# A change to a kernel

A Trainium2 kernel in raw Bass for eight cores. Each change is traced through the code before it is run; then its result is given, and at the end why.

## The inputs

From the reference program:

~~~python
D_MODEL = 1024
BATCH = 8
SEQ = 2048
DEPTH = 4
DEC_BATCH = 128
DEC_SEQ = 1
N_MIXERS = 2
N_POOL_LAYERS = (DEPTH + 1) // 2
N_GMLP_LAYERS = DEPTH // 2
POOL_WINDOWS = (2, 4, 8, 16)
POOL_GROUP = D_MODEL // len(POOL_WINDOWS)
POOL_BUF = max(POOL_WINDOWS) - 1
CHUNK = 128
GMLP_GROUPS = 8
GMLP_WIDTH = D_MODEL
GMLP_GC = GMLP_WIDTH // GMLP_GROUPS
D_FF = ((8 * D_MODEL // 3 + 255) // 256) * 256
EPS = 1e-6
def setup_inputs(seed: int = 0) -> dict:
    key = jax.random.key(seed)
    ks = jax.random.split(key, 24)
    D, F = D_MODEL, D_FF
    nrm = lambda k, shape, s: jax.random.normal(k, shape, jnp.float32) * s
    return {
        "x_prompt": nrm(ks[0], (BATCH, SEQ, D), 1.0),
        "x_sample": nrm(ks[1], (DEC_BATCH, DEC_SEQ, D), 1.0),
        "state_pool": nrm(ks[2], (N_POOL_LAYERS, DEC_BATCH, POOL_BUF, D), 1.0),
        "c_prompt": nrm(ks[3], (BATCH, D), 1.0),
        "c_sample": nrm(ks[4], (DEC_BATCH, D), 1.0),
        "w_ada": nrm(ks[5], (DEPTH, D, 6 * D), 0.5 * D ** -0.5),
        "b_ada": nrm(ks[6], (DEPTH, 6 * D), 0.02),
        "norm_mix": 1.0 + nrm(ks[7], (DEPTH, D), 0.05),
        "norm_ffn": 1.0 + nrm(ks[8], (DEPTH, D), 0.05),
        "norm_final": 1.0 + nrm(ks[9], (D,), 0.05),
        "pool_w_grp": nrm(ks[10], (N_POOL_LAYERS, len(POOL_WINDOWS), POOL_GROUP, POOL_GROUP), POOL_GROUP ** -0.5),
        "pool_scale": 1.0 + nrm(ks[11], (N_POOL_LAYERS, D), 0.1),
        "pool_w_out": nrm(ks[12], (N_POOL_LAYERS, D, D), D ** -0.5),
        "gmlp_w_in": nrm(ks[13], (N_GMLP_LAYERS, D, 2 * GMLP_WIDTH), D ** -0.5),
        "gmlp_ln_g": 1.0 + nrm(ks[14], (N_GMLP_LAYERS, GMLP_WIDTH), 0.05),
        "gmlp_ln_b": nrm(ks[15], (N_GMLP_LAYERS, GMLP_WIDTH), 0.02),
        "gmlp_w_s": nrm(ks[16], (N_GMLP_LAYERS, GMLP_GROUPS, CHUNK, CHUNK), CHUNK ** -0.5),
        "gmlp_b_s": 1.0 + nrm(ks[17], (N_GMLP_LAYERS, GMLP_GROUPS, CHUNK), 0.05),
        "gmlp_w_out": nrm(ks[18], (N_GMLP_LAYERS, GMLP_WIDTH, D), GMLP_WIDTH ** -0.5),
        "ffn_w_gate": nrm(ks[19], (DEPTH, D, F), D ** -0.5),
        "ffn_w_up": nrm(ks[20], (DEPTH, D, F), D ** -0.5),
        "ffn_w_down": nrm(ks[21], (DEPTH, F, D), F ** -0.5),
    }
~~~

## The kernel

This version passes the check below. Parts that the changes do not touch are left out, as marked.

~~~python
import dataclasses
from contextlib import ExitStack
from typing import Callable
import numpy as np
import concourse.bass as bass
import concourse.mybir as mybir
from concourse.bass_utils import run_bass_kernel_spmd
F32 = mybir.dt.float32
BF16 = mybir.dt.bfloat16
AF = mybir.ActivationFunctionType
ALU = mybir.AluOpType
D = 1024
FF = 2816
# ... lines 14 to 20 left out
class Signal:
# ... lines 22 to 24 left out
        self.after = {}
        self.known = False
    def up(self, *event, by=1):
        self.value += by
        self.after[event] = self.value
        return self.handle, by
    def at(self, *event):
        return self.handle, self.after[event] if self.known else 0
    def last(self):
        return self.handle, max(self.after.values(), default=0)
class Waits:
    def __init__(self, engine):
        self.engine = engine
        self.seen = {}
    def wait_ge(self, handle, value):
        if self.seen.get(handle.name, 0) < value:
            self.engine.wait_ge(handle, value)
            self.seen[handle.name] = value
# ... lines 43 to 47 left out
class Ring:
    def __init__(self, n):
        self.n = n
        self.next = 0
        self.place = {}
        self.owner = [None] * n
        self.freed = {}
        self.earlier = {}
        self.kept = set()
    def take(self, owner, freed, n=1, keep=False):
        if owner in self.place:
            return self.place[owner]
# ... lines 60 to 63 left out
        self.place[owner] = p
        before = []
        for q in range(n):
# ... lines 67 to 70 left out
            if keep:
                self.kept.add(p + q)
        self.earlier[owner] = before
        return p
    def drop(self, owner):
        self.kept.discard(self.place[owner])
# ... lines 77 to 79 left out
class Stages:
# ... lines 81 to 102 left out
    down: Callable = skip
# ... lines 104 to 108 left out
class Cfg:
    def __init__(self, SEQ=2048, DEPTH=4):
# ... lines 111 to 117 left out
        self.order = [self.SB] + list(range(self.SB))
# ... lines 119 to 124 left out
def cv_layout(DEPTH):
    NPOOL = (DEPTH + 1) // 2
    NG = max(DEPTH // 2, 1)
    segs = [("b_ada", DEPTH * 48), ("norm_mix", DEPTH * 8), ("norm_ffn", DEPTH * 8),
# ... lines 129 to 135 left out
def walk(p, cfg, plan):
    order, SB = cfg.order, cfg.SB
    ada = {"layer": 0, "next": 0}
    def load(tile):
        plan.get(tile)
# ... lines 141 to 143 left out
    def ada_pop(n=1):
        for _ in range(n):
            i, t = ada["layer"], ada["next"]
            if i >= cfg.DEPTH:
                return
            load(("ada", i, t))
            p.ada_tile(i, t)
            free(("ada", i, t))
# ... lines 152 to 155 left out
            ada["layer"], ada["next"] = (i + 1, 0) if t == 23 else (i, t + 1)
    def ada_need(i, m):
        while ada["layer"] < cfg.DEPTH and (ada["layer"], ada["next"]) <= (i, 4 * m + 3):
            ada_pop()
    def ada_ahead(i, n):
        if ada["layer"] <= i:
            ada_pop(n)
    def pipeline(stages, i):
        for step in range(len(order) + len(stages) - 1):
            if i is not None:
                ada_ahead(i, 2)
            for k, stage in enumerate(stages):
                if 0 <= step - k < len(order):
                    stage(order[step - k])
# ... lines 170 to 184 left out
    def outproj(i):
        def stage(b):
            if b == order[0]:
# ... lines 188 to 191 left out
            if b == order[-1]:
# ... lines 193 to 195 left out
    def pool(i):
        late = []
        def stage(b):
            if b == order[0]:
# ... lines 200 to 216 left out
            if b == order[-1]:
# ... lines 218 to 245 left out
    def down(i, gi):
        grp = cfg.ffn_groups[gi]
        def stage(b):
            if b == order[0]:
                ada_need(i, 5)
                for t in grp:
                    load(("down", i, t))
            p.down(i, gi, b)
            if b == order[-1]:
                for t in grp:
                    free(("down", i, t))
        return stage
    def ffn(i):
        for gi, grp in enumerate(cfg.ffn_groups):
# ... lines 260 to 266 left out
            if gi < len(cfg.ffn_groups) - 1:
                for b in order:
                    down(i, gi)(b)
                ada_ahead(i + 1, 1)
        return down(i, len(cfg.ffn_groups) - 1)
    def final(b):
        for tt in cfg.tiles(b) if cfg.blocks[b].n_p else ["s"]:
# ... lines 274 to 278 left out
    before = xload
# ... lines 280 to 296 left out
        before = ffn(i)
    pipeline([before, norm_a("fin"), final], None)
class Plan:
    def __init__(self, cfg, sg):
        self.cfg, self.sg = cfg, sg
# ... lines 302 to 306 left out
        self.before = {}
# ... lines 308 to 310 left out
    def get(self, tile):
        if tile not in self.slot:
            s = self.unused.pop(0)
            self.slot[tile] = s
            self.previous[tile] = self.holder.get(s)
            self.holder[s] = tile
    def put(self, tile):
        if tile not in self.ended:
            self.ended.add(tile)
            self.unused.append(self.slot[tile])
    def use(self, region, owner, signal, *event):
        if (region, owner) not in self.before:
            self.before[(region, owner)] = self.freed.get(region)
# ... lines 324 to 327 left out
    def xload(self, tt):
        if tt not in self.stage:
            self.stage[tt] = len(self.stage) % 2
        last = ("xin", tt, 0 if tt == "s" else 1)
        for region in (("R0a", "R0b"), ("R1",))[self.stage[tt]]:
            self.use(region, ("x", tt), self.sg.acc, *last)
# ... lines 334 to 339 left out
    def z(self, i, tt):
        last = ("mix", i, min(tt + 1, self.cfg.NTT - 1), 1)
        self.use(("R2a", "R2b", "R3")[tt % 3], ("z", i, tt), self.sg.acc, *last)
# ... lines 343 to 366 left out
        if tt not in self.out:
# ... lines 368 to 370 left out
class Signals:
    def __init__(self, nc, stack):
        def new(name):
            return Signal(stack.enter_context(nc.semaphore(name)))
        self.acc = new("acc")
# ... lines 376 to 379 left out
        self.slot_in = [new("slot_in%d" % s) for s in range(NSLOT)]
# ... lines 381 to 390 left out
        self.cond_new = new("cond_new")
# ... lines 392 to 394 left out
        self.h_new = new("h_new")
# ... lines 396 to 399 left out
        self.ones_new = new("ones_new")
        self.colv_new = new("colv_new")
        self.mod_new = new("mod_new")
        self.amod_new = new("amod_new")
        self.xv_new = new("xv_new")
# ... lines 405 to 421 left out
            s.value = 0
            s.known = True
    def every(self):
        return ([self.acc, self.sq_read, self.y_read, self.consts_in, self.pmat_in, self.scale_in, self.ws_in,
                 self.cb_in, self.out_hist, self.out_np, self.out_ns, self.out_v, self.cond_new, self.xa_new,
                 self.sq_new, self.rstd_new, self.h_new, self.za_new, self.ln_new, self.v_new, self.ya_new,
                 self.ones_new, self.colv_new, self.mod_new, self.amod_new, self.xv_new, self.x_new, self.gated,
                 self.t_new, self.hs_new, self.grp_scaled, self.zv_new, self.pl_new, self.row_new, self.ws_new,
                 self.stat_new, self.vn_new, self.wk_new, self.prod, self.y_new, self.yv_new]
                + self.slot_in + self.x_in + self.hist_in + self.out_y)
def last_read(cfg, tile):
# ... lines 433 to 439 stand in the diff
        "u": ("u", i, 2 * t + 1, end),
        "gate": ("gate", i, t, 1, end),
        "up": ("up", i, t, 1, end),
        "down": ("down", i, t // 4, end, 7),
    }[kind]
def build_program(cfg):
    SEQ, DEPTH, NTT, TOK = cfg.SEQ, cfg.DEPTH, cfg.NTT, cfg.TOK
    blocks, order, SB = cfg.blocks, cfg.order, cfg.SB
    NPOOL = (DEPTH + 1) // 2
    NG = max(DEPTH // 2, 1)
    nc = bass.Bass("TRN2", target_bir_lowering=False)
    def din(name, shape):
        return nc.dram_tensor(name, list(shape), F32, kind="ExternalInput").ap()
    def dout(name, shape):
        return nc.dram_tensor(name, list(shape), F32, kind="ExternalOutput").ap()
# ... lines 455 to 460 left out
    w_ada = din("w_ada", [DEPTH, D, 6 * D])
    b_ada = din("b_ada", [DEPTH, 6 * D])
    norm_mix = din("norm_mix", [DEPTH, D])
    norm_ffn = din("norm_ffn", [DEPTH, D])
# ... lines 465 to 476 left out
    ffn_w_down = din("ffn_w_down", [DEPTH, FF, D])
# ... lines 478 to 482 left out
    segs, cvoff, NCV = cv_layout(DEPTH)
    NCVT = (NCV + 127) // 128
    st = ExitStack()
    def sb(name, shape, dt):
        return st.enter_context(nc.sbuf_tensor(name, list(shape), dt))
    xT = sb("xT", [128, 8, TOK], F32)
    hT = sb("hT", [128, 8, TOK], BF16)
    wk = sb("wk", [128, 8, TOK], BF16)
    wsl = sb("wsl", [128, NSLOT, 2048], BF16)
    mod = sb("mod", [128, 2, 48, 17], F32)
    Amod = sb("Amod", [128, 2, 2, 8, 17], F32)
    colv = sb("colv", [128, NCVT * 128], F32)
    cstt = sb("cstt", [128, NCST], F32)
    ones_m = sb("ones_m", [128, 128], BF16)
    ones_1 = sb("ones_1", [128, 128], BF16)
    scT = sb("scT", [128, 8, 17], BF16)
    rstd = sb("rstd", [128, 2, 512], F32)
    tmp = sb("tmp", [128, 3, 512], F32)
    sq = sb("sq", [128, 3, 512], BF16)
    hs32 = sb("hs32", [128, 8, 16], F32)
    hlast = sb("hlast", [128, 8, 16], F32)
    t16 = sb("t16", [128, 8, 16], F32)
    t16b = sb("t16b", [128, 2, 16], F32)
    small = sb("small", [128, 64], F32)
    ws00 = sb("ws00", [128, 8], F32)
    bs0 = sb("bs0", [128, 8], F32)
    vnT = sb("vnT", [128, 8, 16], F32)
# ... lines 510 to 515 stand in the diff
    R1 = arena[:, 1056:2080]
    R2 = arena[:, 2112:3136]
    R3 = arena[:, 3168:3680]
    stage = [R0, R1]
    zt = [R2[:, 0:512].bitcast(BF16), R2[:, 512:1024].bitcast(BF16), R3.bitcast(BF16)]
    vt = [R2[:, 0:512].bitcast(BF16), R2[:, 512:1024].bitcast(BF16), arena[:, 0:512].bitcast(BF16)]
    wss = R0.rearrange("p (g s) -> p g s", g=8)
    WsT = R3.bitcast(BF16).rearrange("p (g t) -> p g t", g=8)
    hist = [wk[:, 6 + t, 0:2048].bitcast(F32) for t in range(2)]
    ident = cstt[:, 0:128]
    maskT = cstt[:, 128:256]
    sel = cstt[:, 320:352]
    E0 = cstt[:, 352:480]
    sg = Signals(nc, st)
    plan = Plan(cfg, sg)
    banks = Ring(8)
    sq_ring = Ring(3)
    tmp_ring = Ring(3)
    rstd_ring = Ring(2)
# ... lines 535 to 540 stand in the diff
        return wsl[:, plan.slot[tile], :].rearrange("p (j n) -> p j n", j=2)
    def wgroups(tile):
        return wsl[:, plan.slot[tile], :].rearrange("p (g k n) -> p g k n", g=4, k=2)
    def span(b):
        return slice(blocks[b].c0, blocks[b].c0 + blocks[b].n)
    def x_written(kind, c, b):
        if kind != "in":
            return [sg.x_new.at(kind, c, b)]
        past = []
        if blocks[b].n_p:
            past.append((sg.xa_new if c < 4 else sg.xv_new).at(cfg.tiles(b)[-1]))
        if blocks[b].sample:
# ... lines 553 to 557 left out
        i, wh = key
# ... lines 559 to 567 left out
    def tensor_program(pe):
        w = Waits(pe)
        def bank(owner, *freed, keep=False):
            p = banks.take(owner, freed, len(freed), keep)
            for signal, event in banks.earlier[owner]:
                w.wait_ge(*signal.at(*event))
            return p
        def weights(tile):
            w.wait_ge(*sg.slot_in[plan.slot[tile]].at(tile))
        def start():
            w.wait_ge(*sg.consts_in.last())
            for t in range(NCVT):
                n = min(128, NCV - t * 128)
                p = bank(("cv", t), (sg.colv_new, (t,)))
                pe.transpose(ps[:, p, 0:n], R3[0:n, t * 128:(t + 1) * 128], ident[0:n, 0:n]).then_inc(
                    *sg.acc.up("cv", t))
            p = bank(("cc",), (sg.cond_new, (0,)))
            for c in range(8):
# ... lines 586 to 601 stand in the diff
            if tt == "s":
                p = bank(("xin", tt, 0), (sg.xv_new, (tt,)))
                w.wait_ge(*sg.x_in[q].at(tt))
                for c in range(8):
                    ins = pe.transpose(ps[:, p, c * 16:(c + 1) * 16], stage[q][0:NS, c * 128:(c + 1) * 128],
                                       ident[0:NS, 0:NS])
                ins.then_inc(*sg.acc.up("xin", tt, 0))
                return
            p = bank(("xin", tt), (sg.xa_new, (tt,)), (sg.xv_new, (tt,)))
            w.wait_ge(*sg.x_in[q].at(tt))
            for half in range(2):
                for c in range(4):
                    ins = pe.transpose(ps[:, p + half, c * 128:(c + 1) * 128],
                                       stage[q][:, (4 * half + c) * 128:(4 * half + c + 1) * 128], ident)
                ins.then_inc(*sg.acc.up("xin", tt, half))
        def norm_a(key, b):
            n = blocks[b].n
            p = bank(("norm", key, b), (sg.rstd_new, (key, b, 0)), keep=True)
            w.wait_ge(*sg.ones_new.last())
            for c in range(8):
                q = sq_ring.place.get(("norm", key, b, c), 0)
                w.wait_ge(*sg.sq_new.at("norm", key, b, c))
                ins = pe.matmul(ps[:, p, 0:n], ones_m[:, :], sq[:, q, 0:n], start=c == 0, stop=c == 7)
# ... lines 625 to 627 left out
        def norm_b(i, wh, b):
            banks.drop(("norm", (i, wh), b))
        def row_out(owner, src, ready):
            p = bank(owner, (sg.row_new, owner), (sg.row_new, owner))
            w.wait_ge(*ready)
            for c in range(8):
                ins = pe.transpose(ps[0:16, p + c // 4, (c % 4) * 128:(c % 4 + 1) * 128], src[:, c, :], ident)
            ins.then_inc(*sg.acc.up(*owner))
        def pool_sample(i):
            tile = ("grp", i, 0)
            p = bank(("hist", i), (sg.pl_new, (i, 7)))
# ... lines 639 to 646 left out
            p = bank(("mix", i, "s"), (sg.wk_new, ("mix", i, "s")))
            weights(tile)
            w.wait_ge(*sg.grp_scaled.at(i, 1))
            w.wait_ge(*sg.pl_new.at(i, 7))
            for g in range(4):
                for oc in range(2):
                    ch = 2 * g + oc
                    for k in range(2):
                        ins = pe.matmul(ps[:, p, ch * 16:(ch + 1) * 16],
# ... lines 656 to 658 left out
        def pool_z(i, tt):
            tile = ("grp", i, 0)
            p = bank(("z", i, tt), (sg.za_new, (i, tt)), (sg.zv_new, (i, tt)))
            weights(tile)
            w.wait_ge(*sg.grp_scaled.at(i, 1))
            for g in range(4):
                w.wait_ge(*sg.h_new.at(i, 0, 2 * g + 1, h_tile(tt)))
# ... lines 666 to 671 left out
        def pool_mix(i, tt):
            z, zp = zt[tt % 3], zt[(tt - 1) % 3]
            w.wait_ge(*sg.pmat_in.last())
            for quad in range(2):
                p = bank(("mix", i, tt, quad), (sg.wk_new, ("mix", i, tt, quad)))
                w.wait_ge(*(sg.zv_new if quad else sg.za_new).at(i, tt))
                for ci in range(4):
                    c = 4 * quad + ci
                    wi = c // 2
                    kind = 0 if tt else 8
                    ins = pe.matmul(ps[:, p, ci * 128:(ci + 1) * 128], z[:, c * 128:(c + 1) * 128],
                                    pmat[:, (kind + wi) * 128:(kind + wi + 1) * 128], start=True, stop=tt == 0)
# ... lines 684 to 687 left out
        def pool_last(i):
            row_out(("np", i), hlast, sg.h_new.at("last", i, 7))
        def gmlp_prep(i):
            p = bank(("ws0", i), (sg.ws_new, (i, "w")))
            w.wait_ge(*sg.ws_in.at(i))
            pe.matmul(ps[:, p, 0:8], E0, R0[:, 0:1024:128], start=True, stop=True).then_inc(*sg.acc.up("ws0", i))
            for half in range(2):
                p = bank(("wst", i, half), (sg.ws_new, (i, "t", 4 * half + 3)))
# ... lines 696 to 698 left out
            for half in range(2):
                p = bank(("cb", i, half), (sg.ws_new, (i, "c", 4 * half + 3)))
# ... lines 701 to 705 left out
        def v_acc(i, tt, c0, npart):
            p = bank(("v", i, tt), (sg.v_new, (i, tt)), (sg.v_new, (i, tt)))
            for t in range(4):
                weights(("v", i, t))
                for k in range(8):
                    w.wait_ge(*sg.h_new.at(i, 0, k, h_tile(tt)))
                    ins = pe.matmul(ps[0:npart, p + t // 2, (t % 2) * 256:(t % 2 + 1) * 256],
                                    hT[:, k, c0:c0 + npart], wcols(("v", i, t))[:, k, :], start=k == 0, stop=k == 7)
# ... lines 714 to 717 left out
        def v_mix(i, tt):
            p = bank(("vmix", i, tt), (sg.wk_new, ("vmix", i, tt, 3)), (sg.wk_new, ("vmix", i, tt, 7)))
# ... lines 720 to 726 left out
        def v_sample(i):
            v_acc(i, "s", SEQ, NS)
            p = bank(("vz", i), (sg.vn_new, (i, 7)))
# ... lines 730 to 734 left out
        def u_tile(i, t):
            for oc2 in range(2):
                oc = 2 * t + oc2
                for b in order:
                    n = blocks[b].n
                    p = bank(("u", i, oc, b), (sg.prod, ("u", i, oc, b)))
                    weights(("u", i, t))
                    for k in range(8):
                        w.wait_ge(*sg.h_new.at(i, 0, k, b))
                        ins = pe.matmul(ps[:, p, 0:n], wcols(("u", i, t))[:, k, oc2 * 128:(oc2 + 1) * 128],
                                        hT[:, k, span(b)], start=k == 0, stop=k == 7)
                    ins.then_inc(*sg.acc.up("u", i, oc, b))
        def outproj(i, b):
            n = blocks[b].n
            for oc in range(8):
                tile = ("out", i, oc // 2)
                p = bank(("out", i, b, oc), (sg.x_new, (("mix", i), oc, b)))
                weights(tile)
                for k in range(8):
                    w.wait_ge(*mix_written(i, k, b))
                    ins = pe.matmul(ps[:, p, 0:n], wcols(tile)[:, k, (oc % 2) * 128:(oc % 2 + 1) * 128],
                                    wk[:, k, span(b)], start=k == 0, stop=k == 7)
                ins.then_inc(*sg.acc.up("out", i, b, oc))
        def gate_up(i, gi, t):
            for fc in range(2):
                for b in order:
                    n = blocks[b].n
                    pg = bank(("gate", i, t, fc, b), (sg.sq_new, ("silu", i, t, fc, b)))
                    weights(("gate", i, t))
                    for k in range(8):
                        w.wait_ge(*sg.h_new.at(i, 1, k, b))
                        ins = pe.matmul(ps[:, pg, 0:n], wcols(("gate", i, t))[:, k, fc * 128:(fc + 1) * 128],
                                        hT[:, k, span(b)], start=k == 0, stop=k == 7)
                    ins.then_inc(*sg.acc.up("gate", i, t, fc, b))
                    pu = bank(("up", i, t, fc, b), (sg.prod, ("ffn", i, t, fc, b)))
                    weights(("up", i, t))
                    for k in range(8):
                        ins = pe.matmul(ps[:, pu, 0:n], wcols(("up", i, t))[:, k, fc * 128:(fc + 1) * 128],
                                        hT[:, k, span(b)], start=k == 0, stop=k == 7)
                    ins.then_inc(*sg.acc.up("up", i, t, fc, b))
        def down(i, gi, b):
            grp = cfg.ffn_groups[gi]
            n, nk = blocks[b].n, 2 * len(grp)
            for oc in range(8):
                p = bank(("down", i, gi, b, oc), (sg.x_new, (("ffn", i, gi), oc, b)))
                for kk in range(nk):
                    tile = ("down", i, grp[kk // 2])
                    weights(tile)
                    w.wait_ge(*sg.prod.at("ffn", i, grp[kk // 2], kk % 2, b))
                    ins = pe.matmul(ps[:, p, 0:n], wrows(tile)[:, kk % 2, oc * 128:(oc + 1) * 128],
                                    wk[:, kk, span(b)], start=kk == 0, stop=kk == nk - 1)
                ins.then_inc(*sg.acc.up("down", i, gi, b, oc))
        def final(b):
            banks.drop(("norm", "fin", b))
            for tt in cfg.parts(b):
                npart = NS if tt == "s" else 128
                here = (sg.ya_new if plan.by_act(tt) else sg.yv_new, (tt,))
                p = bank(("y", tt), here, here)
                for c in range(8):
                    q = tmp_ring.place.get(("y", tt, c), 0)
# ... lines 795 to 800 left out
        walk(Stages(start=start, ada_tile=ada_tile, xload=xload, norm_a=norm_a, norm_b=norm_b,
                    pool_sample=pool_sample, pool_z=pool_z, pool_mix=pool_mix, pool_last=pool_last,
                    gmlp_prep=gmlp_prep, v_rows=v_rows, v_mix=v_mix, v_sample=v_sample, u_tile=u_tile,
                    outproj=outproj, gate_up=gate_up, down=down, final=final), cfg, plan)
    def scalar_program(act):
        w = Waits(act)
        def start():
            w.wait_ge(*sg.acc.at("cc"))
            p = banks.place.get(("cc",), 0)
            act.activation(out=scT[:, :, :], in_=ps[:, p, 0:136].rearrange("p (c n) -> p c n", c=8),
                           func=AF.Silu).then_inc(*sg.cond_new.up(0))
        def xload(tt):
            if tt == "s":
                return
            p = banks.place.get(("xin", tt), 0)
            w.wait_ge(*sg.acc.at("xin", tt, 0))
# ... lines 817 to 832 left out
        def norm_rstd(key, b, reader):
            n = blocks[b].n
            p = banks.place.get(("norm", key, b), 0)
# ... lines 836 to 839 left out
            w.wait_ge(*sg.ones_new.last())
            act.activation(out=rstd[:, r, 0:n], in_=ps[:, p, 0:n], func=AF.Ln, bias=epsc[:, :],
                           scale=1.0).then_inc(*sg.rstd_new.up(key, b, 0))
            w.wait_ge(*sg.rstd_new.at(key, b, 0))
            act.activation(out=rstd[:, r, 0:n], in_=rstd[:, r, 0:n], func=AF.Exp,
                           scale=-0.5).then_inc(*sg.rstd_new.up(key, b, 1))
        def norm_b(i, wh, b):
            blk = blocks[b]
            last = (sg.hs_new, (i, wh, 7)) if blk.sample else (sg.t_new, (i, wh, 7, b))
            norm_rstd((i, wh), b, last)
            for c in range(8):
                sh = mod[:, i % 2, 24 * wh + c, 0:1]
# ... lines 852 to 858 stand in the diff
                        if c == 0 and i >= 2:
                            w.wait_ge(*sg.acc.at("np", i - 2))
                        act.activation(out=hlast[:, c, :], in_=tmp[:, q, blk.n_p - 16:blk.n_p], func=AF.Identity,
                                       bias=sh, scale=1.0).then_inc(*sg.h_new.up("last", i, c))
                if blk.sample:
                    w.wait_ge(*sg.hs_new.at(i, wh, c))
                    act.copy(out=hT[:, c, SEQ:SEQ + NS], in_=hs32[:, c, :]).then_inc(*sg.h_new.up(i, wh, c, b))
        def pool_z(i, tt):
            p = banks.place.get(("z", i, tt), 0)
            for past in plan.earlier(("R2a", "R2b", "R3")[tt % 3], ("z", i, tt)):
                w.wait_ge(*past)
            w.wait_ge(*sg.acc.at("z", i, tt, 0))
            act.copy(out=zt[tt % 3][:, 0:512], in_=ps[:, p, :]).then_inc(*sg.za_new.up(i, tt))
        def ln_rstd(i, tt, npart, o):
            w.wait_ge(*sg.stat_new.at(i, tt, "mean"))
            w.wait_ge(*sg.ones_new.last())
# ... lines 875 to 879 left out
        def v_norm(i, tt, npart, out):
            o = 16 * plan.stats(tt)
            p = banks.place.get(("v", i, tt), 0)
# ... lines 883 to 898 left out
        def gate_up(i, gi, t):
            for fc in range(2):
                for b in order:
                    n = blocks[b].n
                    p = banks.place.get(("gate", i, t, fc, b), 0)
# ... lines 904 to 907 left out
        def final(b):
            last = cfg.parts(b)[-1]
            norm_rstd("fin", b, (sg.y_new, (last, 7)))
            for tt in cfg.parts(b):
                if plan.by_act(tt):
                    npart = NS if tt == "s" else 128
                    p = banks.place.get(("y", tt), 0)
                    q = plan.out[tt]
                    for region in (("R0a", "R0b"), ("R1",))[q]:
                        for past in plan.earlier(region, ("y", tt)):
                            w.wait_ge(*past)
                    w.wait_ge(*sg.acc.at("y", tt))
                    act.copy(out=stage[q][0:npart, :].rearrange("p (a n) -> p a n", a=2),
                             in_=ps[0:npart, p:p + 2, :]).then_inc(*sg.ya_new.up(tt))
        walk(Stages(start=start, xload=xload, norm_a=norm_a, norm_b=norm_b, pool_z=pool_z, v_rows=v_rows,
                    v_sample=v_sample, gate_up=gate_up, final=final), cfg, plan)
    def vector_program(dve):
        w = Waits(dve)
        def start():
# ... lines 927 to 952 stand in the diff
                p = banks.place.get(("xin", tt), 0)
                dve.tensor_copy(out=xT[:, :, SEQ:SEQ + NS],
                                in_=ps[:, p, 0:128].rearrange("p (c n) -> p c n", c=8)).then_inc(*sg.xv_new.up(tt))
            else:
                p = banks.place.get(("xin", tt), 0)
                dve.tensor_copy(out=xT[:, 4:8, tt * 128:(tt + 1) * 128],
                                in_=ps[:, p + 1, :].rearrange("p (c n) -> p c n", c=4)).then_inc(*sg.xv_new.up(tt))
        def tmp_slot(owner, *freed):
            q = tmp_ring.take(owner, freed)
            for signal, event in tmp_ring.earlier[owner]:
                w.wait_ge(*signal.at(*event))
            return q
        def norm_b(i, wh, b):
# ... lines 966 to 972 stand in the diff
                A = Amod[:, i % 2, wh, c, :]
                last_h = i % 2 == 0 and wh == 0 and blk.c0 + blk.n_p == SEQ
                read = (sg.h_new, ("last", i, c)) if last_h else (sg.h_new, (i, wh, c, b))
                if blk.sample:
                    read = (sg.hs_new, (i, wh, c))
                q = tmp_slot((i, wh, c, b), read)
                if blk.n_p:
                    dve.scalar_tensor_tensor(out=tmp[:, q, 0:blk.n_p], in0=xT[:, c, blk.c0:blk.c0 + blk.n_p],
                                             scalar=A[:, 0:1], in1=rstd[:, r, 0:blk.n_p], op0=ALU.mult,
                                             op1=ALU.mult).then_inc(*sg.t_new.up(i, wh, c, b))
                if blk.sample:
                    n_p = blk.n_p
                    dve.tensor_tensor(out=tmp[:, q, n_p:n_p + NS], in0=xT[:, c, SEQ:SEQ + NS],
                                      in1=rstd[:, r, n_p:n_p + NS], op=ALU.mult).then_inc(*sg.t_new.up(i, wh, c, "s1"))
                    w.wait_ge(*sg.t_new.at(i, wh, c, "s1"))
# ... lines 988 to 994 stand in the diff
                        w.wait_ge(*sg.acc.at("ns", i))
                    dve.tensor_tensor(out=hs32[:, c, :], in0=tmp[:, q, n_p:n_p + NS],
                                      in1=mod[:, i % 2, 24 * wh + c, 1:17],
                                      op=ALU.add).then_inc(*sg.hs_new.up(i, wh, c))
# ... lines 999 to 1005 stand in the diff
                                  op=ALU.mult).then_inc(*sg.gated.up(kind, oc, b))
                w.wait_ge(*sg.gated.at(kind, oc, b))
                dve.tensor_tensor(out=xT[:, oc, SEQ:SEQ + NS], in0=t16b[:, oc % 2, :], in1=xT[:, oc, SEQ:SEQ + NS],
                                  op=ALU.add).then_inc(*sg.x_new.up(kind, oc, b))
            else:
                dve.scalar_tensor_tensor(out=xT[:, oc, span(b)], in0=ps[:, p, 0:blk.n], scalar=g[:, 0:1],
                                         in1=xT[:, oc, span(b)], op0=ALU.mult,
                                         op1=ALU.add).then_inc(*sg.x_new.up(kind, oc, b))
        def outproj(i, b):
            for oc in range(8):
                w.wait_ge(*sg.acc.at("out", i, b, oc))
                for past in x_written(x_of_norm((i, 0)), oc, b):
                    w.wait_ge(*past)
                x_update(("mix", i), i, 2, b, oc, banks.place.get(("out", i, b, oc), 0))
        def down(i, gi, b):
            for oc in range(8):
                w.wait_ge(*sg.acc.at("down", i, gi, b, oc))
                for past in x_written(("ffn", i, gi - 1) if gi else ("mix", i), oc, b):
                    w.wait_ge(*past)
                x_update(("ffn", i, gi), i, 5, b, oc, banks.place.get(("down", i, gi, b, oc), 0))
        def pool_weights(i):
            w.wait_ge(*sg.slot_in[plan.slot[("grp", i, 0)]].at(("grp", i, 0)))
            w.wait_ge(*sg.scale_in.at(i))
            gv = wgroups(("grp", i, 0))
            for k in range(2):
                dve.tensor_tensor(out=gv[:, :, k, :], in0=gv[:, :, k, :], in1=R1.rearrange("p (g n) -> p g n", g=4),
                                  op=ALU.mult).then_inc(*sg.grp_scaled.up(i, k))
        def row_out(region, owner):
            row = {"R1": R1, "R0a": R0}[region]
            p = banks.place.get(owner, 0)
# ... lines 1036 to 1038 left out
            dve.tensor_copy(out=row[0:16, :].rearrange("p (a n) -> p a n", a=2),
                            in_=ps[0:16, p:p + 2, :]).then_inc(*sg.row_new.up(*owner))
        def pool_sample(i):
            p = banks.place.get(("hist", i), 0)
            w.wait_ge(*sg.acc.at("hist", i))
            w.wait_ge(*sg.hs_new.at(i, 0, 7))
            for c in range(8):
                win = WINDOWS[c // 2]
                dve.tensor_scalar(out=t16[:, c, :], in0=hs32[:, c, :], scalar1=1.0 / win - 1.0, scalar2=None,
                                  op0=ALU.mult).then_inc(*sg.pl_new.up(i, c, "t"))
                w.wait_ge(*sg.pl_new.at(i, c, "t"))
                dve.scalar_tensor_tensor(out=pl16[:, c, :], in0=ps[:, p, c * 16:(c + 1) * 16], scalar=1.0 / win,
                                         in1=t16[:, c, :], op0=ALU.mult, op1=ALU.add).then_inc(*sg.pl_new.up(i, c))
            row_out("R1", ("ns", i))
            w.wait_ge(*sg.acc.at("mix", i, "s"))
            dve.tensor_copy(out=wk[:, :, SEQ:SEQ + NS],
                            in_=ps[:, banks.place.get(("mix", i, "s"), 0), 0:128].rearrange(
                                "p (c n) -> p c n", c=8)).then_inc(*sg.wk_new.up("mix", i, "s"))
        def pool_z(i, tt):
            p = banks.place.get(("z", i, tt), 0)
# ... lines 1059 to 1062 left out
        def pool_mix(i, tt):
            for quad in range(2):
                p = banks.place.get(("mix", i, tt, quad), 0)
# ... lines 1066 to 1071 left out
        def gmlp_prep(i):
# ... lines 1073 to 1076 left out
            dve.tensor_copy(out=ws00[:, :], in_=ps[:, banks.place.get(("ws0", i), 0), 0:8]).then_inc(
# ... lines 1078 to 1080 left out
            w.wait_ge(*sg.consts_in.last())
            for g in range(8):
                p = banks.place.get(("wst", i, g // 4), 0)
                w.wait_ge(*sg.acc.at("wst", i, g // 4))
                dve.tensor_tensor(out=WsT[:, g, :], in0=ps[:, p, (g % 4) * 128:(g % 4 + 1) * 128], in1=maskT,
                                  op=ALU.mult).then_inc(*sg.ws_new.up(i, "t", g))
            w.wait_ge(*sg.ws_new.at(i, "b"))
            for g in range(8):
                p = banks.place.get(("cb", i, g // 4), 0)
                w.wait_ge(*sg.acc.at("cb", i, g // 4))
                dve.scalar_tensor_tensor(out=R1[:, g * 128:(g + 1) * 128], in0=ps[:, p, (g % 4) * 128:(g % 4 + 1) * 128],
                                         scalar=cvcol("gmlp_ln_b", j * 8 + g), in1=R1[:, g * 128:(g + 1) * 128],
                                         op0=ALU.mult, op1=ALU.add).then_inc(*sg.ws_new.up(i, "c", g))
        def ln_stats(i, tt, npart):
            o = 16 * plan.stats(tt)
            p = banks.place.get(("v", i, tt), 0)
# ... lines 1097 to 1108 left out
            dve.tensor_scalar(out=small[0:npart, o + 14:o + 15], in0=small[0:npart, o + 12:o + 13],
                              scalar1=small[0:npart, o + 13:o + 14], scalar2=-1.0, op0=ALU.mult,
                              op1=ALU.mult).then_inc(*sg.stat_new.up(i, tt, "bias"))
        def v_rows(i, tt):
            ln_stats(i, tt, 128)
        def v_mix(i, tt):
            w.wait_ge(*sg.ws_new.at(i, "c", 7))
            for g in range(8):
                p = banks.place.get(("vmix", i, tt), 0) + g // 4
                w.wait_ge(*sg.acc.at("vmix", i, tt, g // 4))
                dve.scalar_tensor_tensor(out=wk[:, g, tt * 128:(tt + 1) * 128],
                                         in0=ps[:, p, (g % 4) * 128:(g % 4 + 1) * 128],
                                         scalar=cvcol("gmlp_ln_g", (i // 2) * 8 + g),
                                         in1=R1[:, g * 128:(g + 1) * 128], op0=ALU.mult,
                                         op1=ALU.add).then_inc(*sg.wk_new.up("vmix", i, tt, g))
        def v_sample(i):
            j = i // 2
            ln_stats(i, "s", NS)
            p = banks.place.get(("vz", i), 0)
            w.wait_ge(*sg.acc.at("vz", i))
            for g in range(8):
                dve.tensor_scalar(out=vnT[:, g, :], in0=ps[:, p, g * 16:(g + 1) * 16],
                                  scalar1=cvcol("gmlp_ln_g", j * 8 + g), scalar2=cvcol("gmlp_ln_b", j * 8 + g),
                                  op0=ALU.mult, op1=ALU.add).then_inc(*sg.vn_new.up(i, g))
# ... lines 1133 to 1135 left out
            for g in range(8):
                dve.tensor_scalar(out=wk[:, g, SEQ:SEQ + NS], in0=vnT[:, g, :], scalar1=ws00[:, g:g + 1],
                                  scalar2=bs0[:, g:g + 1], op0=ALU.mult, op1=ALU.add).then_inc(
                    *sg.wk_new.up("vmix", i, "s", g))
        def u_tile(i, t):
            for oc in (2 * t, 2 * t + 1):
                for b in order:
# ... lines 1143 to 1148 left out
                    dve.tensor_tensor(out=wk[:, oc, span(b)], in0=ps[:, banks.place.get(("u", i, oc, b), 0), 0:n],
                                      in1=wk[:, oc, span(b)], op=ALU.mult).then_inc(*sg.prod.up("u", i, oc, b))
        def gate_up(i, gi, t):
            for fc in range(2):
                wc = 2 * cfg.ffn_groups[gi].index(t) + fc
                for b in order:
# ... lines 1155 to 1157 left out
                    dve.tensor_tensor(out=wk[:, wc, span(b)], in0=ps[:, banks.place.get(("up", i, t, fc, b), 0), 0:n],
                                      in1=sq[:, sq_ring.place.get(("silu", i, t, fc, b), 0), 0:n],
                                      op=ALU.mult).then_inc(*sg.prod.up("ffn", i, t, fc, b))
        def final(b):
            r = rstd_ring.place.get(("fin", b), 0)
            for tt in cfg.parts(b):
                npart = NS if tt == "s" else 128
                t0 = SEQ if tt == "s" else tt * 128
                for c in range(8):
# ... lines 1167 to 1171 left out
                    dve.scalar_tensor_tensor(out=tmp[:, q, 0:npart], in0=xT[:, c, t0:t0 + npart],
                                             scalar=cvcol("norm_final", c),
                                             in1=rstd[:, r, t0 - blocks[b].c0:t0 - blocks[b].c0 + npart], op0=ALU.mult,
                                             op1=ALU.mult).then_inc(*sg.y_new.up(tt, c))
                if not plan.by_act(tt):
                    p = banks.place.get(("y", tt), 0)
# ... lines 1178 to 1184 left out
        walk(Stages(start=start, ada_tile=ada_tile, ada_scale=ada_scale, xload=xload, norm_b=norm_b,
                    outproj=outproj, down=down, pool_weights=pool_weights, pool_sample=pool_sample, pool_z=pool_z,
                    pool_mix=pool_mix, pool_last=pool_last, gmlp_prep=gmlp_prep, v_rows=v_rows, v_mix=v_mix,
                    v_sample=v_sample, u_tile=u_tile, gate_up=gate_up, final=final), cfg, plan)
    def gpsimd_program(pool):
        w = Waits(pool)
        def load(tile):
            kind, i, t = tile
            s = plan.slot[tile]
            if plan.previous[tile] is not None:
                w.wait_ge(*sg.acc.at(*last_read(cfg, plan.previous[tile])))
            if kind == "grp":
                for g in range(4):
# ... lines 1198 to 1209 stand in the diff
                    "gate": (ffn_w_gate[i], t * 256),
                    "up": (ffn_w_up[i], t * 256),
                }[kind]
                pool.dma_start(out=wcols(tile), in_=src[:, c0:c0 + 256].rearrange(
                    "(k p) n -> p k n", p=128)).then_inc(*sg.slot_in[s].up(tile, by=16))
        def load_pmat():
            pool.dma_start(out=pmat[:, :], in_=pmat_d[:, :]).then_inc(*sg.pmat_in.up(0, by=16))
        walk(Stages(load=load, load_pmat=load_pmat), cfg, plan)
    def sync_program(sync):
        w = Waits(sync)
        srcs = {
            "b_ada": b_ada.rearrange("l (r p) -> (l r) p", p=128),
            "norm_mix": norm_mix.rearrange("l (r p) -> (l r) p", p=128),
            "norm_ffn": norm_ffn.rearrange("l (r p) -> (l r) p", p=128),
# ... lines 1224 to 1228 left out
        def start():
            sync.dma_start(out=cstt[:, :], in_=cst[:, :]).then_inc(*sg.consts_in.up("cst", by=16))
            for name, nrows in segs:
                o, done = cvoff[name], 0
                while done < nrows:
                    t, p0 = divmod(o + done, 128)
                    n = min(nrows - done, 128 - p0)
                    sync.dma_start(out=R3[p0:p0 + n, t * 128:(t + 1) * 128],
                                   in_=srcs[name][done:done + n, :]).then_inc(*sg.consts_in.up(name, done, by=16))
                    done += n
            sync.dma_start(out=R2[0:1 + NS, :], in_=cc[:, :]).then_inc(*sg.consts_in.up("cc", by=16))
        def xload(tt):
# ... lines 1241 to 1244 left out
            if tt == "s":
                sync.dma_start(out=stage[q][0:NS, :], in_=xs[:, :]).then_inc(*sg.x_in[q].up(tt, by=16))
            else:
                sync.dma_start(out=stage[q], in_=xp[tt * 128:(tt + 1) * 128, :]).then_inc(*sg.x_in[q].up(tt, by=16))
        def pool_prep(i):
            if i:
                w.wait_ge(*sg.acc.at("down", i - 1, 1, order[-1], 7))
            for t in range(2):
                sync.dma_start(out=hist[t][0:120, :],
                               in_=sp[i // 2, 8 * t:8 * t + 8].rearrange("b t d -> (b t) d")).then_inc(
                    *sg.hist_in[t].up(i, by=16))
        def pool_weights(i):
            for past in plan.earlier("R1", ("scale", i)):
                w.wait_ge(*past)
            sync.dma_start(out=R1, in_=pool_scale[i // 2].partition_broadcast(128)).then_inc(
                *sg.scale_in.up(i, by=16))
        def pool_sample(i):
            w.wait_ge(*sg.row_new.at("ns", i))
            sync.dma_start(out=nps[i // 2, :, PB - 1, :], in_=R1[0:16, :]).then_inc(*sg.out_ns.up(i, by=16))
        def pool_last(i):
            w.wait_ge(*sg.row_new.at("np", i))
            sync.dma_start(out=npp[i // 2, :, :], in_=R1[1:16, :]).then_inc(*sg.out_np.up(i, by=16))
        def gmlp_prep(i):
# ... lines 1268 to 1270 left out
            sync.dma_start(out=wss, in_=gmlp_w_s[i // 2].rearrange("g t s -> t g s")).then_inc(
                *sg.ws_in.up(i, by=16))
            for past in plan.earlier("R1", ("cb", i)):
                w.wait_ge(*past)
            sync.dma_start(out=R1, in_=gmlp_b_s[i // 2].rearrange("g t -> (g t)").partition_broadcast(128)).then_inc(
                *sg.cb_in.up(i, by=16))
        def v_sample(i):
            w.wait_ge(*sg.row_new.at("nv", i))
            sync.dma_start(out=ncv[i // 2, :, :], in_=R0[0:16, :]).then_inc(*sg.out_v.up(i, by=16))
        def history():
            for j in range(NPOOL):
                sync.dma_start(out=nps[j, :, 0:PB - 1, :], in_=sp[j, :, 1:PB, :]).then_inc(*sg.out_hist.up(j, by=16))
        def final(b):
            for tt in cfg.parts(b):
                q = plan.out[tt]
                w.wait_ge(*(sg.ya_new if plan.by_act(tt) else sg.yv_new).at(tt))
                if tt == "s":
                    sync.dma_start(out=ys[:, :], in_=stage[q][0:NS, :]).then_inc(*sg.out_y[q].up(tt, by=16))
                else:
                    sync.dma_start(out=yp[tt * 128:(tt + 1) * 128, :], in_=stage[q]).then_inc(
                        *sg.out_y[q].up(tt, by=16))
# ... lines 1292 to 1294 left out
        for out in (sg.out_hist, sg.out_np, sg.out_ns, sg.out_v, sg.out_y[0], sg.out_y[1]):
            w.wait_ge(*out.last())
# ... lines 1297 to 1307 left out
def make_cst():
    c = np.zeros((128, NCST), np.float32)
# ... lines 1310 to 1322 left out
def make_pmat():
    m = np.zeros((128, 12 * 128), np.float32)
# ... lines 1325 to 1335 left out
_WNAMES = ("w_ada", "b_ada", "norm_mix", "norm_ffn", "norm_final", "pool_w_grp", "pool_scale", "pool_w_out",
           "gmlp_w_in", "gmlp_ln_g", "gmlp_ln_b", "gmlp_w_s", "gmlp_b_s", "gmlp_w_out",
           "ffn_w_gate", "ffn_w_up", "ffn_w_down")
# ... lines 1339 to 1371 left out
~~~

## The check

Each version is built for the chip and then run in the instruction-level simulator with its race detector on. The run must end, and the outputs must be finite and agree with the reference within bounds. A version can fail by a data race, a semaphore race, a deadlock, NaN or inf, wrong values, a read of memory that it has not written, or a refusal by the build. The simulator fills memory that was never written with NaN and refuses most reads of bytes that still belong to an earlier tile.

## Change 1, to the kernel above

~~~diff
--- before.py
+++ after.py
@@ -433,7 +433,7 @@
     kind, i, t = tile
     end = cfg.order[-1]
     return {
-        "ada": ("ada", i, 2 * t + 1),
+        "ada": ("ada", i, t),
         "grp": ("z", i, cfg.NTT - 1, 1),
         "out": ("out", i, end, 2 * t + 1),
         "v": ("v", i, "s", t // 2),
@@ -510,6 +510,7 @@
     arena = sb("arena", [128, 3680], F32)
     epsc = sb("epsc", [128, 1], F32)
     pmat = sb("pmat_sb", [128, 12 * 128], BF16)
+    zeros = sb("zeros", [128, 136], BF16)
     pl16 = sb("pl16", [128, 8, 16], BF16)
     ps = st.enter_context(nc.psum_tensor("ps", [128, 8, 512], F32))
     R0 = arena[:, 0:1024]
@@ -535,6 +536,9 @@
     def cvcol(name, row):
         o = cvoff[name] + row
         return colv[:, o:o + 1]
+    def cvcols(name, row):
+        o = cvoff[name] + row
+        return colv[:, o:o + 8].unsqueeze(2).broadcast_to([128, 8, 17])
     def wcols(tile):
         return wsl[:, plan.slot[tile], :].rearrange("p (k n) -> p k n", k=8)
     def wrows(tile):
@@ -586,16 +590,20 @@
                 ins = pe.transpose(ps[:, p, c * 17:(c + 1) * 17], R2[0:17, c * 128:(c + 1) * 128], ident[0:17, 0:17])
             ins.then_inc(*sg.acc.up("cc"))
         def ada_tile(i, t):
-            tile = ("ada", i, t)
-            for oc in range(2):
-                ch = 2 * t + oc
-                p = bank(("ada", i, ch), (sg.mod_new, (i, ch)))
-                weights(tile)
-                w.wait_ge(*sg.cond_new.at(0))
-                for k in range(8):
-                    ins = pe.matmul(ps[:, p, 0:17], wcols(tile)[:, k, oc * 128:(oc + 1) * 128], scT[:, k, :],
-                                    start=k == 0, stop=k == 7)
-                ins.then_inc(*sg.acc.up("ada", i, ch))
+            tile, m, quarter = ("ada", i, t), t // 4, t % 4
+            p = bank(("ada", i, m), (sg.mod_new, (i, m)), keep=True)
+            weights(tile)
+            w.wait_ge(*sg.cond_new.at(0))
+            if quarter == 0:
+                w.wait_ge(*sg.ones_new.last())
+                pe.matmul(ps[:, p, 0:136], ones_m[:, :], zeros[:, :], start=True, stop=False)
+            for j in range(2):
+                for oc in range(8):
+                    ins = pe.matmul(ps[:, p, oc * 17:(oc + 1) * 17], wrows(tile)[:, j, oc * 128:(oc + 1) * 128],
+                                    scT[:, 2 * quarter + j, :], start=False, stop=quarter == 3 and j == 1 and oc == 7)
+            ins.then_inc(*sg.acc.up("ada", i, t))
+            if quarter == 3:
+                banks.drop(("ada", i, m))
         def xload(tt):
             q = plan.stage[tt]
             w.wait_ge(*sg.consts_in.last())
@@ -852,7 +860,7 @@
                 if blk.n_p:
                     q = tmp_ring.place.get((i, wh, c, b), 0)
                     w.wait_ge(*sg.t_new.at(i, wh, c, b))
-                    w.wait_ge(*sg.mod_new.at(i, 24 * wh + 7))
+                    w.wait_ge(*sg.mod_new.at(i, 3 * wh))
                     act.activation(out=hT[:, c, blk.c0:blk.c0 + blk.n_p], in_=tmp[:, q, 0:blk.n_p], func=AF.Identity,
                                    bias=sh, scale=1.0).then_inc(*sg.h_new.up(i, wh, c, b))
                     if i % 2 == 0 and wh == 0 and blk.c0 + blk.n_p == SEQ:
@@ -927,26 +935,29 @@
             dve.memset(ones_m[:, :], 1.0 / 1024.0).then_inc(*sg.ones_new.up(0))
             dve.memset(ones_1[:, :], 1.0).then_inc(*sg.ones_new.up(1))
             dve.memset(epsc[:, :], EPS).then_inc(*sg.ones_new.up(2))
+            dve.memset(zeros[:, :], 0.0).then_inc(*sg.ones_new.up(3))
             for t in range(NCVT):
                 n = min(128, NCV - t * 128)
                 w.wait_ge(*sg.acc.at("cv", t))
                 dve.tensor_copy(out=colv[:, t * 128:t * 128 + n],
                                 in_=ps[:, banks.place.get(("cv", t), 0), 0:n]).then_inc(*sg.colv_new.up(t))
         def ada_tile(i, t):
-            for ch in (2 * t, 2 * t + 1):
-                if i >= 2:
-                    w.wait_ge(*sg.h_new.at(i - 2, 1, 7, order[-1]))
-                w.wait_ge(*sg.colv_new.last())
-                w.wait_ge(*sg.acc.at("ada", i, ch))
-                dve.tensor_scalar(out=mod[:, i % 2, ch, :], in0=ps[:, banks.place.get(("ada", i, ch), 0), 0:17],
-                                  scalar1=cvcol("b_ada", i * 48 + ch), scalar2=None,
-                                  op0=ALU.add).then_inc(*sg.mod_new.up(i, ch))
+            if t % 4 < 3:
+                return
+            m = t // 4
+            if i >= 2:
+                w.wait_ge(*sg.h_new.at(i - 2, 1, 7, order[-1]))
+            w.wait_ge(*sg.colv_new.last())
+            w.wait_ge(*sg.acc.at("ada", i, t))
+            p = banks.place.get(("ada", i, m), 0)
+            dve.tensor_tensor(out=mod[:, i % 2, 8 * m:8 * m + 8, :],
+                              in0=ps[:, p, 0:136].rearrange("p (c n) -> p c n", c=8),
+                              in1=cvcols("b_ada", i * 48 + 8 * m), op=ALU.add).then_inc(*sg.mod_new.up(i, m))
         def ada_scale(i, wh):
-            w.wait_ge(*sg.mod_new.at(i, 24 * wh + 15))
-            for c in range(8):
-                dve.tensor_scalar(out=Amod[:, i % 2, wh, c, :], in0=mod[:, i % 2, 24 * wh + 8 + c, :], scalar1=1.0,
-                                  scalar2=cvcol("norm_ffn" if wh else "norm_mix", i * 8 + c), op0=ALU.add,
-                                  op1=ALU.mult).then_inc(*sg.amod_new.up(i, wh, c))
+            w.wait_ge(*sg.mod_new.at(i, 3 * wh + 1))
+            dve.scalar_tensor_tensor(out=Amod[:, i % 2, wh, :, :], in0=mod[:, i % 2, 24 * wh + 8:24 * wh + 16, :],
+                                     scalar=1.0, in1=cvcols("norm_ffn" if wh else "norm_mix", i * 8), op0=ALU.add,
+                                     op1=ALU.mult).then_inc(*sg.amod_new.up(i, wh))
         def xload(tt):
             w.wait_ge(*sg.acc.at("xin", tt, 0 if tt == "s" else 1))
             if tt == "s":
@@ -966,7 +977,7 @@
             blk = blocks[b]
             r = rstd_ring.place.get(((i, wh), b), 0)
             w.wait_ge(*sg.rstd_new.at((i, wh), b, 1))
-            w.wait_ge(*sg.amod_new.at(i, wh, 7))
+            w.wait_ge(*sg.amod_new.at(i, wh))
             for c in range(8):
                 for past in x_written(x_of_norm((i, wh)), c, b):
                     w.wait_ge(*past)
@@ -988,7 +999,7 @@
                     dve.tensor_tensor(out=tmp[:, q, n_p:n_p + NS], in0=tmp[:, q, n_p:n_p + NS], in1=A[:, 1:17],
                                       op=ALU.mult).then_inc(*sg.t_new.up(i, wh, c, "s2"))
                     w.wait_ge(*sg.t_new.at(i, wh, c, "s2"))
-                    w.wait_ge(*sg.mod_new.at(i, 24 * wh + 7))
+                    w.wait_ge(*sg.mod_new.at(i, 3 * wh))
                     if c == 0 and (i or wh):
                         w.wait_ge(*sg.h_new.at(*((i, 0) if wh else (i - 1, 1)), 7, b))
                     if c == 0 and wh and i % 2 == 0:
@@ -999,7 +1010,7 @@
         def x_update(kind, i, m, b, oc, p):
             blk = blocks[b]
             g = mod[:, i % 2, 8 * m + oc, :]
-            w.wait_ge(*sg.mod_new.at(i, 8 * m + oc))
+            w.wait_ge(*sg.mod_new.at(i, m))
             if blk.sample:
                 n_p = blk.n_p
                 dve.tensor_tensor(out=t16b[:, oc % 2, :], in0=ps[:, p, n_p:n_p + NS], in1=g[:, 1:17],
@@ -1198,12 +1209,13 @@
                     pool.dma_start(out=wgroups(tile)[:, g, :, :],
                                    in_=pool_w_grp[i // 2, g].rearrange("(k p) n -> p k n", p=128)).then_inc(
                         *sg.slot_in[s].up(tile, by=16))
-            elif kind == "down":
-                pool.dma_start(out=wrows(tile), in_=ffn_w_down[i, t * 256:(t + 1) * 256, :].rearrange(
-                    "(j p) n -> p j n", p=128)).then_inc(*sg.slot_in[s].up(tile, by=16))
+            elif kind in ("down", "ada"):
+                src = ffn_w_down[i, t * 256:(t + 1) * 256, :] if kind == "down" else w_ada[
+                    i, (t % 4) * 256:(t % 4 + 1) * 256, (t // 4) * 1024:(t // 4 + 1) * 1024]
+                pool.dma_start(out=wrows(tile), in_=src.rearrange("(j p) n -> p j n", p=128)).then_inc(
+                    *sg.slot_in[s].up(tile, by=16))
             else:
                 src, c0 = {
-                    "ada": (w_ada[i], t * 256),
                     "out": (gmlp_w_out[i // 2] if i % 2 else pool_w_out[i // 2], t * 256),
                     "v": (gmlp_w_in[i // 2], 1024 + t * 256),
                     "u": (gmlp_w_in[i // 2], t * 256),
~~~

### Trace

1. Hunks in diff order.
- `last_read`: the "ada" event becomes `("ada", i, t)`.
- `zeros`: new SBUF tile, [128, 136] BF16, 272 bytes per partition.
- `cvcols`: 8 columns of `colv`, broadcast to [128, 8, 17].
- PE `ada_tile`: one bank per `(i, m)`, kept over four tiles; a zero matmul, then 64 accumulating matmuls of 17 columns.
- ACT `norm_b`: `mod_new` index 24*wh+7 becomes 3*wh.
- DVE `start`: `ones_new.up(3)`. DVE `ada_tile`: one add per m. `ada_scale`: one instruction and one `amod_new`.
- DVE `norm_b` (two hunks) and `x_update`: new wait keys.
- GpSimd `load`: "ada" takes the row-slab layout.

2. Slot release. PE does `ins.then_inc(*sg.acc.up("ada", i, t))` with `ins` the last of a tile's 16 matmuls. `last_read` now names that event, for t from 0 to 23. Does it cover all reads of the slot? The Trainium skill's TensorE page states that matmuls start and complete in program order, so the last increment covers the other 15. The old key 2*t+1 would reach 47, which is no longer signalled, and it is gone. Closed.

3. Space. All `sb(...)` calls are printed, with TOK = 2064. xT 66048, hT 33024, wk 33024: 132096. arena 14720, mod 6528, Amod 2176: 155520. colv, with the visible segments giving at least 272 rows and R3's 512 columns bounding it at four tiles, at most 2048: 157568. cstt with 480 columns 1920: 159488. ones 512, scT 272, rstd 4096, tmp 6144, sq 3072: 173584. hs32, hlast and t16 1536, t16b 128, small 256, ws00 and bs0 64, vnT 512, epsc 4, pmat 3072, pl16 256: 179412. Each slot of wsl is 4096 bytes and `NSLOT` is left out. The SBUF page gives about 208 KiB. Eight slots give 212180, and 212452 with `zeros`; nine would already exceed the limit before the change. So at these figures it fits, by a few hundred bytes at worst before padding, with colv at three tiles 512 more. NCST is left out and could narrow that. No overflow follows from the printed lines.

4. Data layout. Tile t loads rows (t%4)*256 and columns (t//4)*1024 of `w_ada[i]`, as `"(j p) n -> p j n"`. For t=0, j=1: input rows 128 to 255, which meet `scT[:, 1, :]`. For t=6: m=1, quarter 2, rows 512 to 767, columns 1024 to 2047, matched by `scT[:, 4]` and `scT[:, 5]`. For t=23: m=5, quarter 3, `scT[:, 6]` and `scT[:, 7]`, channels 40 to 47. Output oc lands in columns 17*oc to 17*oc+16, which is channel 8m+oc. The slab is 2*1024 elements, the slot's 2048. The cast from F32 stays on the GpSimd queue, where the Trainium skill's DMA page allows it. The increment stays 16 per tile on `slot_in`.

5. Accumulation bits. Do eight column groups in one bank clear each other? Quarter 0 issues `pe.matmul(ps[:, p, 0:136], ones_m[:, :], zeros[:, :], start=True, stop=False)`, the only `start=True` of the group. The PSUM page states that such a matmul clears the bits of the whole bank on the written quadrants, overwrites, and sets the bits of its columns. So columns 0 to 135 hold 0 with bits set, and each later `start=False` matmul adds. Column 17*oc gets 2 adds per tile, 8 over four tiles, the full 1024-row contraction. 136 fp32 columns are 544 bytes, inside 2 KiB. `stop` falls only on the very last matmul; the page says last_mm has no observable effect. Other matmuls between the quarters use other banks, provided the bank stays reserved.

6. Reservation. Is the bank held from quarter 0 to 3? `bank(..., keep=True)` adds it to `kept`; later quarters hit `if owner in self.place: return self.place[owner]`, and `earlier[owner]` repeats the same waits, which `Waits.seen` drops. Quarter 3 calls `banks.drop`. The search that skips kept banks is in lines left out, but the norm banks rely on the same `kept`. In a middle trip, for example with norm_a of two consecutive blocks open, three banks may be kept. The eight banks form four disjoint adjacent pairs, and three kept banks spoil at most three, so an owner needing two can still be placed.

7. Deadlock from the longer hold? The next owner of a dropped bank waits for `mod_new (i, m)`, raised by DVE in its `ada_tile(i, 4m+3)`. That comes at the same walk position as PE's drop, and DVE waits there for `acc ("ada", i, 4m+3)`, `colv_new` and, for i>=2, `h_new(i-2, 1, 7, order[-1])`, all from that walk position or earlier. Without `keep`, a wrap before quarter 3 would wait on a future event; `keep` rules that out. Nothing circular appears.

8. Does DVE's read of the bank meet a PE write? Its wait is for t=4m+3, whose increment is on the sixty-fourth matmul. PE next writes the bank only after `mod_new (i, m)`. Columns 0:136 are all written. For t%4 < 3 DVE returns and leaves no signal; nobody awaits one. Closed.

9. `zeros` and `ones_m`: who writes before the first read? DVE memsets both and raises `ones_new` to 4; PE does `w.wait_ge(*sg.ones_new.last())`, and `last()` is the maximum over recorded events, now 4. DVE's memset precedes any wait of its own that depends on PE's ada work. The product (1/1024)*0 is 0, never NaN.

10. DVE operands. `tensor_tensor` has one PSUM tensor input, contiguous fp32, and one SBUF input with a zero last step; the PSUM page allows one PSUM input. `scalar_tensor_tensor` in `ada_scale` has two SBUF inputs, both starting at partition 0. It computes (mod + 1)*norm, the old formula. Shapes are all [128, 8, 17]. `cvcols("b_ada", i*48 + 8m)` takes rows 8m to 8m+7; `colv` is flat over its tiles, so crossing 128 is harmless. `unsqueeze` and `broadcast_to` are not used elsewhere in the printed code; the Trainium skill does not say, so a little doubt stays.

11. Wait keys. The old ch 24*wh+7 belongs to tile 12*wh+3, which is the last of m=3*wh. The old 24*wh+15 is tile 12*wh+7, the last of m=3*wh+1. The old 8*m+7 is tile 4*m+3. Each new event therefore arises at the walk position of the old one. Could `x_update` now wait at oc=0 for a later position? No `ada_pop` runs inside its oc loop, so tile 4m+3 already preceded the stage. `ada_scale` is called in lines left out, but its old self-wait required tile 12*wh+7 to come earlier. On DVE, `Amod` is read after `amod_new.at(i, wh)`, which the single instruction raises.

12. Overwriting `mod[:, i%2]`. ACT's reads as bias for layer i-2 end before `h_new(i-2, 1, 7, order[-1])`, still awaited. The gate and scale reads of i-2 are DVE's own, and waits that DVE has passed since then cover them. All eight chunks are written under the same wait. Closed.

13. Weighing. No certain fault was found. The riskiest new access is accumulation into one bank over four tiles interleaved with other work; it closes by the single `start=True` zero matmul together with `keep=True` until quarter 3. What remains is tight space and the broadcast method. The forecast is a pass.

Verdict before the run: it passes the check (chance of passing: 85 in 100).

### Result

The version failed with a data race.

~~~text
PsumBankConflict: PSUM bank conflict (core 0): PE WRITE(ps) and the earlier DVE READ(ps) both use PSUM bank 0, partitions 0-31, and nothing orders them: the earlier instruction is DVE instruction #11 and engine PE is only synchronized with DVE instructions through #6.
Prior Instruction I-23604 : DVE TensorCopy out=[dt.float32@xT_set+2048:[[16512, 128], [2064, 8], [1, 16]]] in=[dt.float32@ps_set:[[4096, 128], [1, 128]]]  update:S[xv_new]++1
Current Instruction I-279 :  PE Matmult out=[dt.float32@ps_set:[[4096, 128], [1, 128]]] in=[dt.float32@cstt_set:[[480, 128], [1, 128]], dt.float32@arena_set+1056:[[3680, 128], [1, 128]]] start_tensor_calc=True stop_tensor_calc=True is_transpose=True tile_size=(128, 128) tile_position=(0, 0) 
~~~

## Trying a fix

DVE #11 is the `("xin", "s")` copy, reading bank 0; the PE write is a stage R1 transpose into bank 0, likely tile 0. PE takes the sample's bank under `("xin", tt, 0)`, but DVE looks up `("xin", tt)`, an absent key, and gets the default 0. Likely order: three `cv` banks, `cc`, ten ada tiles, then the sample. Before the change those tiles took 20 banks, and (4+20) mod 8 is 0, the default by luck. The new `bank(("ada", i, m), ..., keep=True)` takes three, so the sample gets bank 7 and tile 0 gets 0 and 1, waiting only for `colv_new` through #6. DVE also copies the wrong bank. Both sides need one key; renaming PE's owner repairs one line. The other printed owner and lookup pairs agree.

~~~diff
--- before.py
+++ after.py
@@ -609,5 +609,5 @@
             w.wait_ge(*sg.consts_in.last())
             if tt == "s":
-                p = bank(("xin", tt, 0), (sg.xv_new, (tt,)))
+                p = bank(("xin", tt), (sg.xv_new, (tt,)))
                 w.wait_ge(*sg.x_in[q].at(tt))
                 for c in range(8):
~~~

DVE now reads the bank that the sample's transposes filled, and its next owner waits for `xv_new` of "s". Tile 0 may write bank 0 after `colv_new` alone, since the sample copy no longer touches it. Event names, counts, placement and space stay as they were. The risk is a fault hidden so far: the kept ada bank beside kept norm banks, the broadcast operands, or a left-out line that relies on an old key. These look sound as printed, so a pass is likely. Chance of passing: 88 in 100.

The patched version passed the check.

The run confirms that one key for the sample's bank removes the race and gives outputs within bounds; the patched version was not run on a chip. It cures the fault, adds no wait and keeps the whole change. The cause's placement of banks, and with it the forecast's claim about tile 0, guesses at left-out lines, and the pass does not prove it. The default 0 in the other `banks.place.get` calls could still hide a later mismatch.

## Why change 1 failed

The rule that decides the case is the code's own: the ring orders a bank by the owner key that PE registers, and nothing registers a read that reaches a bank through the default of `banks.place.get`.

Before the change no order protected that read as such. It was safe because the sample's bank must have been 0, so the default named the bank whose next owner waits for `xv_new`.

A chip would be harmed: DVE copies the wrong bank into the sample columns, and the PSUM page says an overlapping TensorE write and VectorE read in one bank and quadrant raises PSUM_COLLISION (not run).

The trace in hindsight. No step visited DVE's `xload`, although its opening lines stand in the `ada_scale` hunk as context and its lookup is printed in the listing. Step 6 traced the new holding of banks only for its span and for capacity ("three kept banks spoil at most three"). Step 8 checked only the ada bank's own reader. Neither asked what moving every other owner to a new bank would do.

Such a move is harmless only if each reader looks up the key its writer took. Comparing the two keys for "s" shows the mismatch, and the default shows that only bank 0 could make it right. Counting banks per m, eight before and one after, shows the placement shifting.

The search behind step 13's "No certain fault was found" was therefore too narrow, and its forecast of a pass and its choice of the ada accumulation as the riskiest access were wrong. Step 3's figure for `cstt` agrees with the 480 columns in the message, and the patched version's pass bears out that the space suffices and that the broadcast operands are accepted.

To carry over. When a change alters how many PSUM banks a shared ring hands out, match the owner key of every lookup to the key its writer took, including in untouched code, and treat a lookup that defaults to 0 as right only while that owner really gets bank 0.
